# Recurrent, pooling and chunk-mixing branches merged, then a gated feed-forward block

A Trainium2 kernel in Tile, and a series of changes to it. Each change is traced through the code, then its result is given.

The kernel keeps 520 tokens as columns and eight feature blocks of 128 as tiles, and splits activations and weights into a float32r high part and remainder so that three matmuls per `k` and token half give nearly full precision. `run_jobs` walks a list of matmul jobs: it loads and splits weight chunks a few places ahead, accumulates each job in a two-bank PSUM tile, then calls `post` and whatever closures have fallen due by `now[0]`. The closures carry the recurrence, pooling and norm work on the vector, scalar and GpSimd engines between matmuls. Activations share the `NA` slots of tag `a`, and the framework derives every semaphore from tile accesses, with each engine's instructions kept, under `tc.manual_schedule()`, in the order in which the code writes them.

## The inputs

The reference program's inputs, by name, type and shape:

~~~text
x_prompt: float32 [1, 512, 1024]
x_sample: float32 [8, 1, 1024]
state_pool: float32 [1, 8, 15, 512]
state_rnn_conv: float32 [1, 8, 3, 1024]
state_rnn_h: float32 [1, 8, 1024]
state_ffn_conv: float32 [1, 8, 2, 3072]
norm1_g: float32 [1, 1024]
w_in: float32 [1, 1024, 6656]
pool_w: float32 [1, 4, 128, 128]
pool_scale: float32 [1, 512]
rnn_conv_w: float32 [1, 4, 1024]
rnn_conv_b: float32 [1, 1024]
lru_wa: float32 [1, 8, 128, 128]
lru_ba: float32 [1, 1024]
lru_wx: float32 [1, 8, 128, 128]
lru_bx: float32 [1, 1024]
lru_lambda: float32 [1, 1024]
chunk_vnorm_g: float32 [1, 512]
chunk_ws: float32 [1, 4, 128, 128]
chunk_bs: float32 [1, 4, 128]
w_pa: float32 [1, 512, 1024]
w_pb: float32 [1, 1024, 1024]
w_pc: float32 [1, 512, 1024]
w_o: float32 [1, 1024, 1024]
norm2_g: float32 [1, 1024]
ffn_wg: float32 [1, 1024, 3072]
ffn_wu: float32 [1, 1024, 3072]
ffn_conv_w: float32 [1, 3, 3072]
ffn_conv_b: float32 [1, 3072]
ffn_wd: float32 [1, 3072, 1024]
final_norm_g: float32 [1024]
~~~

## The kernel

This version passes the check below.

~~~python
from contextlib import ExitStack
import numpy as np
import concourse.bass as bass
import concourse.tile as tile
from concourse import mybir
from concourse._compat import with_exitstack
F32 = mybir.dt.float32
F32R = mybir.dt.float32r
BF16 = mybir.dt.bfloat16
AF = mybir.ActivationFunctionType
ALU = mybir.AluOpType
PSUM = bass.MemoryType.PSUM
P = 128
D = 1024
SEQ = 512
NS = 8
T = SEQ + NS
TH = T // 2
KD = D // P
DP = 512
DC = 512
FF = 3 * D
MF = FF // P
HALF = MF // 2
KW = 6
EPS = 1e-6
WINDOWS = (2, 4, 8, 16)
T_A, T_BX, T_BG, T_U, T_V, T_GA, T_GB, T_GC = 0, 4, 12, 20, 24, 28, 36, 44
_PARAMS = [
    ("g1", 8), ("rcw", 32), ("rcb", 8), ("ba", 8), ("bx", 8), ("lam", 8), ("psc", 4), ("gv", 4),
    ("g2", 8), ("fcw", 72), ("fcb", 24), ("gf", 8), ("ws0", 4), ("bs0", 4),
]
PCOL, _o = {}, 0
for _n, _c in _PARAMS:
    PCOL[_n] = (_o, _c)
    _o += _c
NPAR = _o
S_H, S_RC, S_FF, S_PL = 0, 64, 64 + 192, 64 + 192 + 384
NSTATE = S_PL + 480
@with_exitstack
def trunk_kernel(ctx: ExitStack, tc: tile.TileContext, t: dict, o: dict):
    nc = tc.nc
    v, s, g, te = nc.vector, nc.scalar, nc.gpsimd, nc.tensor
    const = ctx.enter_context(tc.tile_pool(name="const", bufs=1))
    wp = ctx.enter_context(tc.tile_pool(name="wp", bufs=2))
    ap_ = ctx.enter_context(tc.tile_pool(name="act", bufs=1))
    pp = ctx.enter_context(tc.tile_pool(name="pp", bufs=4, space=PSUM))
    ctx.enter_context(tc.manual_schedule())
    def A(name, dt=F32, w=T):
        return ap_.tile([P, 536], dt, name=name, tag="a", bufs=NA)[:, :w]
    def PS(name):
        return pp.tile([P, 2, 512], F32, name=name, tag="ps")
    def acc(ps):
        return ps[:, :, :TH]
    def two(x):
        return x.rearrange("p (h c) -> p h c", h=2)
    def f(x):
        return x.bitcast(F32)
    xT = [A(f"x{k}") for k in range(KD)]
    par = const.tile([P, NPAR], F32, name="par")
    nc.scalar.dma_start(par, t["par"])
    sts = const.tile([P, NSTATE], F32, name="sts")
    wsT = const.tile([P, 4, P], F32, name="wsT")
    bsb = const.tile([P, 4, P], F32, name="bsb")
    def pc(n, i=0, m=1):
        c = PCOL[n][0] + i
        return par[:, c:c + m]
    class Chunk:
        def __init__(self, src, nk, nt=1, tag="", size=1024):
            self.src, self.nk, self.nt, self.tag, self.size = src, nk, nt, tag, size
            self.n = nk * nt * P
        def load(self, parts=(0, None)):
            if not hasattr(self, "raw"):
                self.raw = wp.tile([P, self.size], F32, name="raw" + self.tag, bufs=2 if self.tag else RAW)
            q = slice(parts[0] * P, parts[1] * P if parts[1] else self.n)
            nc.sync.dma_start(self.raw[:, q], self.src[:, q])
        def high(self, parts=(0, None)):
            if not hasattr(self, "h"):
                self.h = wp.tile([P, self.size], F32R, name="wh" + self.tag, bufs=2 if self.tag else HS)
            q = slice(parts[0] * P, parts[1] * P if parts[1] else self.n)
            s.activation(self.h[:, q], self.raw[:, q], AF.Copy)
        def low(self, parts=(0, None)):
            if not hasattr(self, "l"):
                self.l = wp.tile([P, self.size], F32R, name="wl" + self.tag, bufs=2 if self.tag else LS)
            q = slice(parts[0] * P, parts[1] * P if parts[1] else self.n)
            v.tensor_sub(self.l[:, q], self.raw[:, q], f(self.h[:, q]))
        def w(self, k, a=0):
            c = (k * self.nt + a) * P
            return self.h[:, c:c + P], self.l[:, c:c + P]
    def mm(ps, w, x, first, last, halves=(0, 1)):
        ops = ((w[0], x[0]), (w[0], x[1]), (w[1], x[0]))
        for n, (ww, xx) in enumerate(ops):
            for h in halves:
                te.matmul(ps[:, h, :TH], ww, xx[:, h * TH:(h + 1) * TH],
                          start=first and n == 0, stop=last and n == 2)
    now = [0.0]
    later = []
    def after(n, fn):
        later.append((now[0] + n, len(later) + done[0], fn))
    done = [0]
    def run_later(until):
        while later and min(later)[0] <= until:
            e = min(later)
            later.remove(e)
            done[0] += 1
            e[2]()
    def chain(n, fns):
        for i, fn in enumerate(fns):
            if fn:
                after(n + i, fn)
    jobs, order = [], []
    def job(parts, post, pre=None, halves=(0, 1), mid=None):
        jobs.append((parts, post, pre, halves, mid))
        for c, _, _ in parts:
            if c not in order:
                order.append(c)
    def run_jobs():
        ahead = [(LOADS, "raw", Chunk.load), (HLEAD, "h", Chunk.high), (LLEAD, "l", Chunk.low)]
        at = [0] * 3
        for n0 in [0, *range(2, len(jobs))]:
            group = jobs[n0:n0 + (2 if n0 == 0 else 1)]
            for _, _, pre, _, _ in group:
                if pre:
                    pre()
            i = max(order.index(c) for parts, *_ in group for c, _, _ in parts)
            for n, (lead, what, fn) in enumerate(ahead):
                while at[n] <= min(i + lead, len(order) - 1):
                    if not hasattr(order[at[n]], what):
                        fn(order[at[n]])
                    at[n] += 1
            pss = [PS("pj") for _ in group]
            ops = [[(c, a, X, k) for c, a, X in parts for k in range(c.nk)] for parts, *_ in group]
            for n, each in enumerate(zip(*ops)):
                for (c, a, X, k), ps, (_, _, _, halves, mid) in zip(each, pss, group):
                    if mid and mid[0] == n:
                        mid[1]()
                    mm(ps, c.w(k, a), X(k), n == 0, n == len(ops[0]) - 1, halves)
            for ps, each, (_, post, _, halves, _) in zip(pss, ops, group):
                now[0] += len(each) / 8 * len(halves) / 2
                post(ps)
                run_later(now[0] + 1e-6)
        run_later(1e9)
    def win(i):
        return Chunk(t["w_in"][i], KD)
    c_lru = [Chunk(t["lru"][i], 4, 1, "q", 512) for i in range(4)]
    c_pw = Chunk(t["pool_w"], 4, 1, "q", 512)
    ones = const.tile([P, 1], F32, name="ones")
    g.memset(ones, 1.0)
    ident = const.tile([P, P], F32, name="ident")
    g.memset(ident, 1.0)
    g.affine_select(out=ident, in_=ident, compare_op=ALU.is_equal, fill=0.0, base=0,
                    pattern=[[-1, P]], channel_multiplier=1)
    onesr = const.tile([P, P], F32R, name="onesr")
    v.tensor_copy(onesr, ones.to_broadcast([P, P]))
    small = const.tile([P, 4 * 23 + 8 * 11 + 8 * 9 + 24 * 10 + 4 * 8], F32, name="small")
    so, views = 0, {}
    for n, a, b in (("pool", 4, 23), ("rc", 8, 11), ("h", 8, 9), ("ff", 24, 10), ("cv", 4, 8)):
        views[n] = small[:, so:so + a * b].rearrange("p (a b) -> p a b", b=b)
        so += a * b
    rc = const.tile([P, 16], F32, name="rc")
    hb = const.tile([P, 16], F32, name="hb")
    sp2 = const.tile([P, 8], F32, name="sp2")
    sc = [const.tile([P, 8], F32, name=f"sc{i}") for i in range(4)]
    rst = const.tile([P, 8, NS], F32, name="rst")
    fst = const.tile([P, MF, NS], F32, name="fst")
    cx = const.tile([P, MF, NS], F32, name="cx")
    rcs = sts[:, S_RC:S_FF].rearrange("p (j r b) -> p j r b", j=8, r=3)
    ffs = sts[:, S_FF:S_PL].rearrange("p (m r b) -> p m r b", m=MF, r=2)
    pls = sts[:, S_PL:].rearrange("p (g b r) -> p g b r", g=4, b=NS)
    h0s = sts[:, S_H:S_RC].rearrange("p (j b) -> p j b", b=NS)
    def state_conv(r, n, taps, st, w, b):
        bc = lambda q: q.unsqueeze(2).to_broadcast([P, n, NS])
        for i in range(taps):
            d = r if i == 0 else cx[:, :n]
            g.tensor_tensor(d, st[:, :, i, :], bc(pc(w, i * n, n)), op=ALU.mult)
            g.tensor_tensor(r, r, d if i else bc(pc(b, 0, n)), op=ALU.add)
    def constants():
        nc.sync.dma_start(sts, t["sts"])
        nc.sync.dma_start(wsT, t["wsT"])
        nc.sync.dma_start(bsb.rearrange("p g i -> p (g i)"), t["bs"].partition_broadcast(P))
        g.iota(rc, pattern=[[1, 16]], base=1, channel_multiplier=0, allow_small_or_imprecise_dtypes=True)
        g.affine_select(out=wsT, in_=wsT, compare_op=ALU.is_ge, fill=0.0, base=0,
                        pattern=[[0, 4], [1, P]], channel_multiplier=-1)
        state_conv(rst, 8, 3, rcs, "rcw", "rcb")
        state_conv(fst, MF, 2, ffs, "fcw", "fcb")
        nc.gpsimd.dma_start(o["pool_old"], t["state_pool"][:, 1:, :])
        nc.gpsimd.dma_start(o["rconv_old"], t["state_rnn_conv"][:, 1:, :])
        nc.gpsimd.dma_start(o["ffn_old"], t["state_ffn_conv"][:, 1:, :])
    def softplus():
        lam = pc("lam", 0, 8)
        v.reciprocal(rc, rc)
        v.tensor_scalar_mul(hb, par[:, PCOL["ba"][0]:PCOL["ba"][0] + 16], 0.5)
        v.tensor_scalar_mul(sc[0], lam, -1.0)
        v.tensor_tensor(sc[1], sc[0], lam, op=ALU.max)
        s.activation(sc[2], sc[1], AF.Exp, scale=-1.0)
        v.tensor_scalar_add(sc[1], sc[2], 2.0)
        v.reciprocal(sc[3], sc[1])
        v.tensor_mul(sc[1], sc[2], sc[3])
        v.tensor_mul(sc[2], sc[1], sc[1])
        v.tensor_scalar(sc[3], sc[2], 1.0 / 17, 1.0 / 15, op0=ALU.mult, op1=ALU.add)
        for n in (13, 11, 9, 7, 5, 3, 1):
            v.tensor_mul(sc[3], sc[3], sc[2])
            v.tensor_scalar_add(sc[3], sc[3], 1.0 / n)
        v.tensor_mul(sc[3], sc[3], sc[1])
        v.tensor_scalar(sc[0], sc[0], 0.0, 2.0, op0=ALU.max, op1=ALU.mult)
        v.scalar_tensor_tensor(sp2, sc[3], 4.0, sc[0], op0=ALU.mult, op1=ALU.add)
    def hilo(x, name):
        h, l = A(name + "h", F32R), A(name + "l", F32R)
        s.activation(h, x, AF.Copy)
        v.tensor_sub(l, x, f(h))
        return h, l
    def hilos(xs, names):
        r = [(A(n + "h", F32R), A(n + "l", F32R)) for n in names]
        for x, (h, _) in zip(xs, r):
            s.activation(h, x, AF.Copy)
        for x, (h, l) in zip(xs, r):
            v.tensor_sub(l, x, f(h))
        return r
    def hilo_scaled(x, sc_, name):
        h, l = A(name + "h", F32R), A(name + "l", F32R)
        s.activation(h, x, AF.Copy, scale=sc_)
        v.scalar_tensor_tensor(l, x, sc_, f(h), op0=ALU.mult, op1=ALU.subtract)
        return h, l
    def square_add(a, x, name):
        q = A(name)
        s.activation(q, x, AF.Square)
        if a is None:
            return q
        v.tensor_add(a, a, q)
        return a
    def rstd_small(sums, d, name, c0=0, n=5, m=T // 5):
        ps = PS(name + "p")[:m, 0, :n]
        for i, sm in enumerate(sums):
            for q in range(n):
                te.matmul(ps[:, q:q + 1], sm[:, c0 + q * m:c0 + q * m + m], ones,
                          start=i + q == 0, stop=i == len(sums) - 1 and q == n - 1)
        w = [const.tile([P, 8], F32, name=f"{name}{i}")[:m, :n] for i in range(3)]
        rh, rl = [const.tile([P, 8], F32R, name=f"{name}{i}")[:m, :n] for i in "hl"]
        dg = [A(f"{name}d{i}", F32R)[:m, :n * m] for i in range(2)]
        def diag(i, x):
            v.tensor_tensor(dg[i].rearrange("p (n m) -> p n m", n=n), ident[:m, :m].unsqueeze(1).to_broadcast([m, n, m]),
                            f(x).unsqueeze(2).to_broadcast([m, n, m]), op=ALU.mult)
        v.tensor_scalar(w[0], ps, 1.0 / d, EPS, op0=ALU.mult, op1=ALU.add)
        s.activation(w[1], w[0], AF.Sqrt)
        with nc.allow_low_precision(reason="the second part makes up for it"):
            v.reciprocal(rh, w[1])
        v.tensor_mul(w[2], f(rh), f(rh))
        v.tensor_mul(w[2], w[2], w[0])
        diag(0, rh)
        v.tensor_scalar(w[2], w[2], -0.5, 0.5, op0=ALU.mult, op1=ALU.add)
        v.tensor_mul(rl, w[2], f(rh))
        diag(1, rl)
        return dg, m, n * m
    def rstd_psum(r, name):
        r, m, tot = r
        ps = PS(name + "b")
        for i, dg in enumerate(r):
            for h in range(tot // TH):
                te.matmul(ps[:, h, :TH], onesr[:m, :], dg[:, h * TH:(h + 1) * TH], start=i == 0, stop=i == 1)
        return ps
    def rstd_bcast(r, name):
        out = A(name + "r")
        s.activation(two(out), acc(rstd_psum(r, name)), AF.Copy)
        return out
    xg, xn, rs1 = [], [], []
    first = [win(T_BX + j) for j in range(8)]
    order += first[:2]
    sq1 = [None]
    def norm1_sums():
        for k in range(KD):
            sq1[0] = square_add(sq1[0], xT[k], f"xq{k}")
    def norm1_apply(ks):
        ys = [A(f"xs{k}") for k in ks]
        for y, k in zip(ys, ks):
            v.scalar_tensor_tensor(y, xT[k], pc("g1", k), rs1[0], op0=ALU.mult, op1=ALU.mult)
        xn.extend(hilos(ys, [f"xn{k}_" for k in ks]))
    hs = [None] * 8
    def lru(j, ext):
        d = {}
        def conv():
            y = A(f"bc{j}")
            d["bc"] = y
            s.activation(y[:, :SEQ], ext[:, 0:SEQ], AF.Identity, scale=pc("rcw", j), bias=pc("rcb", j))
            for r in range(1, 4):
                v.scalar_tensor_tensor(y[:, :SEQ], ext[:, r:r + SEQ], pc("rcw", 8 * r + j), y[:, :SEQ],
                                       op0=ALU.mult, op1=ALU.add)
            v.scalar_tensor_tensor(y[:, SEQ:], ext[:, 3 + SEQ:], pc("rcw", 24 + j), rst[:, j, :],
                                   op0=ALU.mult, op1=ALU.add)
            if j % 2 == 0:
                c_lru[j // 2].load()
        def split():
            d["x"] = hilo(d["bc"], f"bc{j}_")
            if j % 2 == 0:
                c_lru[j // 2].high()
                c_lru[j // 2].low()
        def gates():
            for n, off in (("r", 0), ("i", 8)):
                ps = PS("lru")
                mm(ps, c_lru[j // 2].w(2 * (j % 2) + off // 8), d["x"], True, True)
                y = A(f"{n}{j}")
                s.activation(two(y), acc(ps), AF.Tanh, scale=0.5, bias=hb[:, off + j:off + j + 1])
                d[n] = y
            th = d["r"]
            s.activation(th, th, AF.Tanh, scale=sp2[:, j:j + 1], bias=sp2[:, j:j + 1])
        def decay():
            th, u = d["r"], d["i"]
            v.scalar_tensor_tensor(u, u, 1.0, d["bc"], op0=ALU.add, op1=ALU.mult)
            q = A(f"q{j}")
            d["q"] = q
            g.tensor_scalar(th, th, 0.0, None, op0=ALU.max)
            g.tensor_scalar(q, th, 1.0, None, op0=ALU.add)
        def recip0():
            v.reciprocal(d["q"][:, :TH], d["q"][:, :TH])
        def recip1():
            v.reciprocal(d["q"][:, TH:], d["q"][:, TH:])
        def coef():
            q, u, th = d["q"], d["i"], d["r"]
            v.tensor_mul(u, u, q)
            v.tensor_mul(q, q, th)
            g.tensor_scalar(q, q, -2.0, 1.0, op0=ALU.mult, op1=ALU.add)
            roots.append((th, scan))
            if j % 2:
                for x, _ in roots:
                    s.activation(x, x, AF.Sqrt)
                chain(1, [fn for _, fn in roots])
                roots.clear()
        def scan():
            a, b, sq = d["q"], d["i"], d["r"]
            v.tensor_mul(b, b, sq)
            h = A(f"h{j}")
            hs[j] = h
            v.tensor_tensor_scan(h[:, :SEQ], a[:, :SEQ], b[:, :SEQ], 0.0, op0=ALU.mult, op1=ALU.add)
            v.tensor_mul(h[:, SEQ:], a[:, SEQ:], h0s[:, j, :])
            v.tensor_add(h[:, SEQ:], h[:, SEQ:], b[:, SEQ:])
            v.tensor_copy(views["h"][:, j, :], h[:, SEQ - 1:])
        return conv, split, None, gates, decay, recip0, recip1, coef
    roots = []
    held = {}
    def bx_raw(j, ps):
        ext = A(f"bx{j}", w=3 + T)
        g.memset(ext[:, :3], 0.0)
        s.activation(two(ext[:, 3:]), acc(ps), AF.Copy)
        held[j] = ext
    def bx_post(j, ps=None):
        if ps is None:
            ext = held.pop(j)
            v.tensor_mul(ext[:, 3:], ext[:, 3:], rs1[0])
        else:
            ext = A(f"bx{j}", w=3 + T)
            g.memset(ext[:, :3], 0.0)
            v.tensor_mul(two(ext[:, 3:]), acc(ps), two(rs1[0]))
        v.tensor_copy(views["rc"][:, j, :], ext[:, SEQ:])
        chain(max(0, int(LRU0 + LRUS * j) - now[0]), lru(j, ext))
    def bx_job(j):
        def post(ps):
            if j < 5:
                bx_raw(j, ps)
            else:
                bx_post(j, ps)
            if j == 0:
                norm1_sums()
            elif j == 3:
                rs1.append(rstd_small([sq1[0]], D, "n1"))
            elif j >= 4:
                if j == 4:
                    rs1[0] = rstd_bcast(rs1[0], "n1")
                if j < 7:
                    norm1_apply(range(3 * j - 12, min(3 * j - 9, 8)))
                after(RAWLAG, lambda: bx_post(j - 4))
                if j == 7:
                    after(RAWLAG + 0.5, lambda: bx_post(4))
        job([(first[j], 0, lambda k: xg[k])], post)
    for j in range(8):
        bx_job(j)
    ya = [None] * 4
    pd = [None] * 4
    merged = [None] * 8
    def pool_post(gi, ps):
        w = WINDOWS[gi]
        n = 15 + SEQ
        a = A(f"a{gi}", w=15 + T)
        g.memset(a[:, :15], 0.0)
        s.activation(two(a[:, 15:]), acc(ps), AF.Copy)
        x = A(f"pd{gi}")
        st = x[:, SEQ:]
        d = {}
        def sums():
            g.tensor_copy(views["pool"][:, gi, :], a[:, SEQ:])
            v.tensor_reduce(st, pls[:, gi, :, 16 - w:], axis=mybir.AxisListType.X, op=ALU.add)
            cur, k = a, 1
            while k < w:
                y = A(f"ps{gi}_{k}", w=n)
                lo = 2 * k - 1
                g.tensor_add(y[:, lo:n], cur[:, lo:n], cur[:, lo - k:n - k])
                cur, k = y, 2 * k
            d["cur"] = cur
        def means():
            cur = d["cur"]
            v.tensor_add(st, st, a[:, 15 + SEQ:])
            v.scalar_tensor_tensor(st, st, 1.0 / w, a[:, 15 + SEQ:], op0=ALU.mult, op1=ALU.subtract)
            v.scalar_tensor_tensor(x[:, :SEQ], cur[:, 15:n], 1.0 / w, a[:, 15:n], op0=ALU.mult, op1=ALU.subtract)
            v.tensor_mul(x[:, :w - 1], cur[:, 15:14 + w], rc[:, :w - 1])
            v.tensor_sub(x[:, :w - 1], x[:, :w - 1], a[:, 15:14 + w])
        def split():
            pd[gi] = hilo(x, f"pd{gi}_")
        def out():
            ps = PS("po")
            mm(ps, c_pw.w(gi), pd[gi], True, True)
            h, l = A(f"ya{gi}h", F32R), A(f"ya{gi}l", F32R)
            s.activation(two(h), acc(ps), AF.Copy, scale=pc("psc", gi))
            v.scalar_tensor_tensor(two(l), acc(ps), pc("psc", gi), two(f(h)), op0=ALU.mult, op1=ALU.subtract)
            ya[gi] = (h, l)
        chain(1, [sums, means, split, None, out])
    def pool_w():
        c_pw.load()
        c_pw.high()
        c_pw.low()
    ga = {}
    def a_job(gi):
        job([(win(T_A + gi), 0, lambda k: xn[k])], lambda ps, gi=gi: pool_post(gi, ps), pool_w if gi == 0 else None)
    def gate_jobs(i0, js, gt):
        for j in js:
            def post(ps, j=j):
                y = A("gt")
                s.activation(two(y), acc(ps), AF.Tanh, scale=0.5)
                gt[j] = y
            job([(win(i0 + j), 0, lambda k: xn[k])], post)
    def merge_jobs(c, i, X, gt, first):
        for a in range(2):
            def post(ps, j=2 * i + a):
                y = gt.pop(j)
                v.scalar_tensor_tensor(two(y), two(y), 1.0, acc(ps), op0=ALU.add, op1=ALU.mult)
                if first:
                    merged[j] = y
                else:
                    v.tensor_add(merged[j], merged[j], y)
            job([(c, a, lambda k: X[k])], post)
    def branch(i0, src, X, gt, n, lead, first):
        cs = [Chunk(src[i], 4, 2) for i in range(4)]
        gate_jobs(i0, range(n, n + lead), gt)
        for i in range(4):
            gate_jobs(i0, range(n + lead + 2 * i, min(8, n + lead + 2 * i + 2)), gt)
            merge_jobs(cs[i], i, X, gt, first)
    for gi in range(4):
        a_job(gi)
        gate_jobs(T_GA, range(sum(GA[:gi]), sum(GA[:gi + 1])), ga)
    branch(T_GA, t["w_pa"], ya, ga, sum(GA), GLEAD, True)
    vt = [None] * 4
    vst = [None]
    vtok = [None] * 4
    yc = [None] * 4
    mix = {}
    us = {}
    def v_post(k, ps):
        vt[k] = A(f"v{k}")
        s.activation(two(vt[k]), acc(ps), AF.Gelu_apprx_tanh)
        vst[0] = square_add(vst[0], vt[k], f"vq{k}")
    def vnorm_a():
        vst[0] = rstd_small([vst[0]], DC, "nv")
    def vnorm_b():
        r = rstd_bcast(vst[0], "nv")
        for k in range(4):
            v.scalar_tensor_tensor(vt[k], vt[k], pc("gv", k), r, op0=ALU.mult, op1=ALU.mult)
            v.tensor_copy(views["cv"][:, k, :], vt[k][:, SEQ:])
    def vtrans(c):
        ps = PS("vt")
        for k in range(4):
            te.transpose(ps[:, 0, k * P:(k + 1) * P], vt[k][:, c * P:(c + 1) * P], ident)
        vtok[c] = A(f"vtok{c}", w=512)
        s.activation(vtok[c], ps[:, 0, :], AF.Copy)
    def vmix(k):
        ps = PS("vm")
        for c in range(4):
            te.matmul(ps[:, 0, c * P:(c + 1) * P], vtok[c][:, k * P:(k + 1) * P], wsT[:, k, :], start=True, stop=True)
        m = A(f"mix{k}")
        v.tensor_tensor(m[:, :SEQ].rearrange("p (c i) -> p c i", c=4), ps[:, 0, :].rearrange("p (c i) -> p c i", c=4),
                        bsb[:, k:k + 1, :].to_broadcast([P, 4, P]), op=ALU.add)
        v.tensor_scalar(m[:, SEQ:], vt[k][:, SEQ:], pc("ws0", k), pc("bs0", k), op0=ALU.mult, op1=ALU.add)
        v.tensor_mul(us[k], us[k], m)
    def u_post(k, ps):
        us[k] = A(f"u{k}")
        s.activation(two(us[k]), acc(ps), AF.Gelu_apprx_tanh)
    def yc_split(k):
        yc[k] = hilo(us[k], f"yc{k}_")
    def v_last(ps):
        v_post(3, ps)
        chain(1, [
            vnorm_a, None, vnorm_b, None, lambda: (vtrans(0), vtrans(1)), lambda: (vtrans(2), vtrans(3)),
            lambda: (vmix(0), vmix(1)), lambda: (vmix(2), vmix(3), yc_split(0), yc_split(1)),
            lambda: (yc_split(2), yc_split(3)),
        ])
    for k in range(4):
        job([(win(T_V + k), 0, lambda k: xn[k])], v_last if k == 3 else lambda ps, k=k: v_post(k, ps))
    for k in range(4):
        job([(win(T_U + k), 0, lambda k: xn[k])], lambda ps, k=k: u_post(k, ps))
    branch(T_GC, t["w_pc"], yc, {}, 0, CLEAD, False)
    yb = [None] * 8
    mg = [None] * 8
    gb = {}
    def bg_post(j, ps):
        y = A(f"bg{j}")
        s.activation(two(y), acc(ps), AF.Gelu_apprx_tanh)
        v.tensor_mul(y, y, hs[j])
        yb[j] = hilo(y, f"yb{j}_")
    def pb_post(j, ps):
        y = gb[j]
        v.scalar_tensor_tensor(two(y), two(y), 1.0, acc(ps), op0=ALU.add, op1=ALU.mult)
        v.tensor_add(y, y, merged[j])
        mg[j] = hilo_scaled(y, 0.5, f"mg{j}_")
    for j in range(8):
        job([(win(T_BG + j), 0, lambda k: xn[k])], lambda ps, j=j: bg_post(j, ps))
    gate_jobs(T_GB, range(8), gb)
    for j in range(8):
        job([(Chunk(t["w_pb"][j], KD), 0, lambda k: yb[k])], lambda ps, j=j: pb_post(j, ps))
    xg2 = [None] * 8
    x1 = xT
    st2 = [None]
    def wo_post(j, ps):
        v.tensor_add(two(x1[j]), acc(ps), two(x1[j]))
        xg2[j] = hilo_scaled(x1[j], pc("g2", j), f"x1{j}_")
        st2[0] = square_add(st2[0], x1[j], f"x1q{j}")
    for j in range(8):
        job([(Chunk(t["w_o"][j], KD), 0, lambda k: mg[k])], lambda ps, j=j: wo_post(j, ps))
    rs2 = [None]
    st3 = [None, None]
    root = const.tile([P, 1], F32, name="root")
    fy = {}
    def fg_post(m, ps):
        ext = A(f"fg{m}", w=2 + T)
        g.memset(ext[:, :2], 0.0)
        if rs2[0] is None:
            s.activation(two(ext[:, 2:]), acc(ps), AF.Copy)
            return ext
        v.tensor_mul(two(ext[:, 2:]), acc(ps), two(rs2[0]))
        fg_rest(m, ext)
    def fg_rest(m, ext):
        v.tensor_copy(views["ff"][:, m, :], ext[:, SEQ:])
        y = A(f"fc{m}")
        s.activation(y[:, :SEQ], ext[:, :SEQ], AF.Identity, scale=pc("fcw", m), bias=pc("fcb", m))
        for r in range(1, 3):
            v.scalar_tensor_tensor(y[:, :SEQ], ext[:, r:r + SEQ], pc("fcw", r * MF + m), y[:, :SEQ],
                                   op0=ALU.mult, op1=ALU.add)
        v.scalar_tensor_tensor(y[:, SEQ:], ext[:, 2 + SEQ:], pc("fcw", 2 * MF + m), fst[:, m, :],
                               op0=ALU.mult, op1=ALU.add)
        s.activation(y, y, AF.Gelu_apprx_tanh)
        v.tensor_mul(y, y, rs2[0])
        fy[m] = y
    def g_post(m, ps):
        ext = fg_post(m, ps)
        if m == 0:
            held[0] = ext
            n2[0] = rstd_small([st2[0]], D, "n2")
        elif m == 1:
            rs2[0] = rstd_bcast(n2[0], "n2")
            for i, x in enumerate((held.pop(0), ext)):
                v.tensor_mul(x[:, 2:], x[:, 2:], rs2[0])
                fg_rest(i, x)
    n2 = [None]
    hh = [None] * MF
    def u2_post(m, ps):
        y = fy.pop(m)
        v.tensor_mul(two(y), acc(ps), two(y))
        hh[m] = hilo(y, f"h{m}_")
    def dn_post(p, j, ps, halves):
        if len(halves) == 2:
            v.tensor_add(two(x1[j]), acc(ps), two(x1[j]))
            if p == 1:
                if j == 0:
                    nc.scalar.dma_start(o["small"], small)
                    s.activation(root, ones, AF.Sqrt)
                st3[0] = square_add(st3[0], x1[j], f"x2q{j}")
            return
        h = halves[0]
        c = slice(h * TH, h * TH + TH)
        v.tensor_add(x1[j][:, c], ps[:, h, :TH], x1[j][:, c])
        q = A(f"x2q{j}{h}")
        v.tensor_mul(q[:, c], x1[j][:, c], x1[j][:, c])
        if j < 7:
            v.tensor_add(st3[0][:, c], st3[0][:, c], q[:, c])
        else:
            st3[1] = q
            if h == 1:
                last(1, sums(1))
    def sums(h):
        return rstd_small([st3[0], st3[1]], D, f"n3{h}", h * TH, 4, TH // 4)
    def last(h, r):
        ps = rstd_psum(r, f"n3{h}")
        c = slice(h * TH, h * TH + TH)
        for i, (j0, n) in enumerate(YG):
            y = A(f"y{h}{j0}", w=n * TH).rearrange("p (n c) -> p n c", n=n)
            for j in range(j0, j0 + n):
                v.scalar_tensor_tensor(y[:, j - j0, :], x1[j][:, c], pc("gf", j), ps[:, 0, :TH],
                                       op0=ALU.mult, op1=ALU.mult)
            (nc.sync if i % 2 == 0 else nc.scalar).dma_start(o["y"][:, j0:j0 + n, c], y)
    for p in range(2):
        for i in range(HALF // 2):
            for m in (p * HALF + 2 * i, p * HALF + 2 * i + 1):
                job([(Chunk(t["wg"][m], KD), 0, lambda k: xg2[k])], lambda ps, m=m: g_post(m, ps))
            for m in (p * HALF + 2 * i, p * HALF + 2 * i + 1):
                job([(Chunk(t["wu"][m], KD), 0, lambda k: xg2[k])], lambda ps, m=m: u2_post(m, ps))
        cs = [[(Chunk(t["wd"][p, j, q], KW), 0, lambda k, o=p * HALF + q * KW: hh[o + k]) for q in range(2)]
              for j in range(8)]
        n = 8 if p == 0 else 6
        for js, halves in ((range(n), (0, 1)), (range(n, 8), (0,)), (range(n, 8), (1,))):
            for j in js:
                mid = (TAIL, lambda: n2.append(sums(0))) if halves == (1,) and j == 6 else None
                mid = (0, lambda: last(0, n2.pop())) if halves == (1,) and j == 7 else mid
                job(cs[j], lambda ps, p=p, j=j, halves=halves: dn_post(p, j, ps, halves), None, halves, mid)
    warm = const.tile([P, 1], F32, name="warm")
    s.activation(warm, ones, AF.Gelu_apprx_tanh)
    wz = const.tile([P, 512], BF16, name="wz")
    v.memset(wz, 0.0)
    ps = PS("warm")
    for _ in range(WARM):
        te.matmul(ps[:, 0, :], wz[:, :P], wz, start=True, stop=True)
    c0, c1 = order[:2]
    for k in range(KD):
        nc.sync.dma_start(xT[k], t["x"][:, k, :])
        if k % 2 == 0:
            c0.load((k, k + 2))
            c1.load((k, k + 2))
    for k in range(KD):
        h, l = A(f"xg{k}_h", F32R), A(f"xg{k}_l", F32R)
        s.activation(h, xT[k], AF.Copy, scale=pc("g1", k))
        if k % 2 == 0:
            for c in (c0, c1):
                c.high((k, k + 2))
        v.scalar_tensor_tensor(l, xT[k], pc("g1", k), f(h), op0=ALU.mult, op1=ALU.subtract)
        if k % 2 == 0:
            for c in (c0, c1):
                c.low((k, k + 2))
        xg.append((h, l))
    after(1, constants)
    after(4, softplus)
    run_jobs()
NA, RAW, HS, LS, LOADS, HLEAD, LLEAD = 60, 4, 5, 4, 3, 3, 2
LRU0, LRUS, GLEAD, CLEAD = 8, 3.25, 6, 4
TAIL = 4
WARM = 9
YG = ((0, 1), (1, 2), (3, 2), (5, 2), (7, 1))
GA = (1, 1, 0, 0)
RAWLAG = 1
_SMALL = 4 * 23 + 8 * 11 + 8 * 9 + 24 * 10 + 4 * 8
_OUTS = {
    "y": (P, KD, T), "small": (P, _SMALL), "pool_old": (NS, 14, DP), "rconv_old": (NS, 2, D), "ffn_old": (NS, 1, FF),
}
def _layout(w):
    w = {k: np.asarray(a) for k, a in w.items()}
    con = np.ascontiguousarray
    def feat(a):
        return np.moveaxis(a.reshape(*a.shape[:-1], -1, P), -1, 0)
    def cols(a, nk, cw):
        n = a.shape[1] // cw
        return con(a.reshape(nk, P, n, cw).transpose(2, 1, 0, 3).reshape(n, P, nk * cw))
    x = np.concatenate([w["x_prompt"][0], w["x_sample"][:, 0]], 0)
    r = {"x": con(x.T.reshape(KD, P, T).transpose(1, 0, 2))}
    r["w_in"] = cols(w["w_in"][0], KD, P)
    r["w_pa"] = cols(w["w_pa"][0], 4, 2 * P)
    r["w_pb"] = cols(w["w_pb"][0], KD, P)
    r["w_pc"] = cols(w["w_pc"][0], 4, 2 * P)
    r["w_o"] = cols(w["w_o"][0], KD, P)
    r["wg"] = cols(w["ffn_wg"][0], KD, P)
    r["wu"] = cols(w["ffn_wu"][0], KD, P)
    wd = w["ffn_wd"][0].reshape(2, 2, KW, P, 8, P)
    r["wd"] = con(wd.transpose(0, 4, 1, 3, 2, 5).reshape(2, 8, 2, P, KW * P))
    lru = np.stack([w["lru_wa"][0], w["lru_wx"][0]])
    r["lru"] = con(lru.reshape(2, 4, 2, P, P).transpose(1, 3, 2, 0, 4).reshape(4, P, 512))
    r["pool_w"] = con(w["pool_w"][0].transpose(1, 0, 2).reshape(P, 512))
    r["wsT"] = con(w["chunk_ws"][0].transpose(2, 0, 1))
    r["bs"] = con(w["chunk_bs"][0].reshape(512))
    spread = lambda a: np.broadcast_to(a[None], (P, 4))
    r["par"] = con(np.concatenate([
        feat(w["norm1_g"][0]), feat(w["rnn_conv_w"][0]).reshape(P, 32), feat(w["rnn_conv_b"][0]),
        feat(w["lru_ba"][0]), feat(w["lru_bx"][0]), feat(w["lru_lambda"][0]), feat(w["pool_scale"][0]),
        feat(w["chunk_vnorm_g"][0]), feat(w["norm2_g"][0]), feat(w["ffn_conv_w"][0]).reshape(P, 72),
        feat(w["ffn_conv_b"][0]), feat(w["final_norm_g"]), spread(w["chunk_ws"][0][:, 0, 0]),
        spread(w["chunk_bs"][0][:, 0]),
    ], 1))
    sp, sr, sh, sf = (w[n][0] for n in ("state_pool", "state_rnn_conv", "state_rnn_h", "state_ffn_conv"))
    r["sts"] = con(np.concatenate([
        feat(sh).transpose(0, 2, 1).reshape(P, 64), feat(sr).transpose(0, 3, 2, 1).reshape(P, 192),
        feat(sf).transpose(0, 3, 2, 1).reshape(P, 384), feat(sp).transpose(0, 3, 1, 2).reshape(P, 480),
    ], 1))
    r["state_pool"], r["state_rnn_conv"], r["state_ffn_conv"] = con(sp), con(sr), con(sf)
    return r
def _results(r):
    y = r["y"].transpose(2, 1, 0).reshape(T, D)
    out, so = {}, 0
    for n, a, b in (("pool", 4, 23), ("rc", 8, 11), ("h", 8, 9), ("ff", 24, 10), ("cv", 4, 8)):
        q = r["small"][:, so:so + a * b].reshape(P, a, b)
        out[n] = q.transpose(2, 1, 0).reshape(b, a * P)
        so += a * b
    def state(n, rows, old):
        q = out[n]
        new = np.concatenate([r[old], q[rows:, None, :]], 1) if old else q[rows:]
        return q[None, None, :rows], new[None]
    pool = state("pool", 15, "pool_old")
    rconv = state("rc", 3, "rconv_old")
    ffn = state("ff", 2, "ffn_old")
    con = np.ascontiguousarray
    return tuple(con(a) for a in (
        y[None, :SEQ], y[SEQ:, None], *pool, *rconv, out["h"][None, :1], out["h"][None, 1:], *ffn,
        out["cv"][None, :, None, :],
    ))
def kernel(**inputs):
    import concourse.bacc as _bacc
    import concourse.tile as _tile
    from concourse.bass_utils import run_bass_kernel_spmd as _run
    nc = _bacc.Bacc("TRN2", target_bir_lowering=False, num_devices=1)
    arrays = {f"in_{n}": a for n, a in _layout(inputs).items()}
    t = {n[3:]: nc.dram_tensor(n, a.shape, F32, kind="ExternalInput").ap() for n, a in arrays.items()}
    o = {n: nc.dram_tensor(f"out_{n}", shape, F32, kind="ExternalOutput").ap() for n, shape in _OUTS.items()}
    with _tile.TileContext(nc) as tc:
        trunk_kernel(tc, t, o)
    r = _run(nc, [arrays], core_ids=[0])
    return _results({n: r.results[0][f"out_{n}"] for n in _OUTS})
~~~

## The check

Each version is built for the chip and then run in the instruction-level simulator with its race detector on. The run must end, and the outputs must be finite and agree with the reference within bounds. A version can fail by a data race (a PSUM bank conflict among them), a semaphore race, a deadlock, NaN or inf, wrong values, a read of memory that it has not written, or a refusal by the build. The simulator fills memory that was never written with NaN and refuses most reads of bytes that still belong to an earlier tile. Tile gives a tile its slot at its first write; tiles of one tag take their slots in the order in which the code first writes them, while other ready work may be reordered; a deadlock over slots is found when the kernel is built.

## Change 1, to the kernel above

~~~diff
--- before.py
+++ after.py
@@ -158,8 +158,7 @@
         views[n] = small[:, so:so + a * b].rearrange("p (a b) -> p a b", b=b)
         so += a * b
     rc = const.tile([P, 16], F32, name="rc")
-    hb = const.tile([P, 16], F32, name="hb")
-    sp2 = const.tile([P, 8], F32, name="sp2")
+    sp4 = const.tile([P, 8], F32, name="sp4")
     sc = [const.tile([P, 8], F32, name=f"sc{i}") for i in range(4)]
     rst = const.tile([P, 8, NS], F32, name="rst")
     fst = const.tile([P, MF, NS], F32, name="fst")
@@ -189,7 +188,6 @@
     def softplus():
         lam = pc("lam", 0, 8)
         v.reciprocal(rc, rc)
-        v.tensor_scalar_mul(hb, par[:, PCOL["ba"][0]:PCOL["ba"][0] + 16], 0.5)
         v.tensor_scalar_mul(sc[0], lam, -1.0)
         v.tensor_tensor(sc[1], sc[0], lam, op=ALU.max)
         s.activation(sc[2], sc[1], AF.Exp, scale=-1.0)
@@ -202,8 +200,8 @@
             v.tensor_mul(sc[3], sc[3], sc[2])
             v.tensor_scalar_add(sc[3], sc[3], 1.0 / n)
         v.tensor_mul(sc[3], sc[3], sc[1])
-        v.tensor_scalar(sc[0], sc[0], 0.0, 2.0, op0=ALU.max, op1=ALU.mult)
-        v.scalar_tensor_tensor(sp2, sc[3], 4.0, sc[0], op0=ALU.mult, op1=ALU.add)
+        v.tensor_scalar(sc[0], sc[0], 0.0, 4.0, op0=ALU.max, op1=ALU.mult)
+        v.scalar_tensor_tensor(sp4, sc[3], 8.0, sc[0], op0=ALU.mult, op1=ALU.add)
     def hilo(x, name):
         h, l = A(name + "h", F32R), A(name + "l", F32R)
         s.activation(h, x, AF.Copy)
@@ -298,16 +296,15 @@
                 ps = PS("lru")
                 mm(ps, c_lru[j // 2].w(2 * (j % 2) + off // 8), d["x"], True, True)
                 y = A(f"{n}{j}")
-                s.activation(two(y), acc(ps), AF.Tanh, scale=0.5, bias=hb[:, off + j:off + j + 1])
+                s.activation(two(y), acc(ps), AF.Sigmoid, bias=pc("bx" if off else "ba", j))
                 d[n] = y
             th = d["r"]
-            s.activation(th, th, AF.Tanh, scale=sp2[:, j:j + 1], bias=sp2[:, j:j + 1])
+            s.activation(th, th, AF.Tanh, scale=sp4[:, j:j + 1])
         def decay():
             th, u = d["r"], d["i"]
-            v.scalar_tensor_tensor(u, u, 1.0, d["bc"], op0=ALU.add, op1=ALU.mult)
+            v.scalar_tensor_tensor(u, u, 2.0, d["bc"], op0=ALU.mult, op1=ALU.mult)
             q = A(f"q{j}")
             d["q"] = q
-            g.tensor_scalar(th, th, 0.0, None, op0=ALU.max)
             g.tensor_scalar(q, th, 1.0, None, op0=ALU.add)
         def recip0():
             v.reciprocal(d["q"][:, :TH], d["q"][:, :TH])
@@ -422,14 +419,14 @@
         for j in js:
             def post(ps, j=j):
                 y = A("gt")
-                s.activation(two(y), acc(ps), AF.Tanh, scale=0.5)
+                s.activation(two(y), acc(ps), AF.Sigmoid)
                 gt[j] = y
             job([(win(i0 + j), 0, lambda k: xn[k])], post)
     def merge_jobs(c, i, X, gt, first):
         for a in range(2):
             def post(ps, j=2 * i + a):
                 y = gt.pop(j)
-                v.scalar_tensor_tensor(two(y), two(y), 1.0, acc(ps), op0=ALU.add, op1=ALU.mult)
+                v.tensor_mul(two(y), acc(ps), two(y))
                 if first:
                     merged[j] = y
                 else:
@@ -504,9 +501,9 @@
         yb[j] = hilo(y, f"yb{j}_")
     def pb_post(j, ps):
         y = gb[j]
-        v.scalar_tensor_tensor(two(y), two(y), 1.0, acc(ps), op0=ALU.add, op1=ALU.mult)
+        v.tensor_mul(two(y), acc(ps), two(y))
         v.tensor_add(y, y, merged[j])
-        mg[j] = hilo_scaled(y, 0.5, f"mg{j}_")
+        mg[j] = hilo(y, f"mg{j}_")
     for j in range(8):
         job([(win(T_BG + j), 0, lambda k: xn[k])], lambda ps, j=j: bg_post(j, ps))
     gate_jobs(T_GB, range(8), gb)
@@ -607,7 +604,7 @@
                 mid = (0, lambda: last(0, n2.pop())) if halves == (1,) and j == 7 else mid
                 job(cs[j], lambda ps, p=p, j=j, halves=halves: dn_post(p, j, ps, halves), None, halves, mid)
     warm = const.tile([P, 1], F32, name="warm")
-    s.activation(warm, ones, AF.Gelu_apprx_tanh)
+    s.activation(warm, ones, AF.Exp)
     wz = const.tile([P, 512], BF16, name="wz")
     v.memset(wz, 0.0)
     ps = PS("warm")
@@ -634,7 +631,7 @@
     after(4, softplus)
     run_jobs()
 NA, RAW, HS, LS, LOADS, HLEAD, LLEAD = 60, 4, 5, 4, 3, 3, 2
-LRU0, LRUS, GLEAD, CLEAD = 8, 3.25, 6, 4
+LRU0, LRUS, GLEAD, CLEAD = 8, 3.4, 6, 4
 TAIL = 4
 WARM = 9
 YG = ((0, 1), (1, 2), (3, 2), (5, 2), (7, 1))
~~~

The change replaces the tanh-based gates with `AF.Sigmoid`, folds the factors of two into `sp4`, `decay` and `pb_post`, drops the clamp of `th` at zero, warms up with `AF.Exp`, and raises `LRUS` to 3.4. Two things are to be checked: whether `th` stays non-negative up to the `AF.Sqrt` in `coef`, and whether the 60 slots of tag `a` suffice under the later `lru` chains.

`sc[2]` is the exponential of minus `|lam|`, above zero, and `sc[3]` is built from it by products and sums of positive terms. `sp4` adds eight times `sc[3]` to a value clamped at 0, so it is positive. The sigmoid gives `d["r"]` no less than 0, and `scale=sp4[:, j:j + 1]` comes without a bias, so the tanh returns a non-negative `th`. `decay` and `coef` only read `th` before the `AF.Sqrt`. The factors of two agree: `u` becomes twice the sigmoid times `bc`, and every gate is now a plain sigmoid.

An eight-`k` job adds 1 to `now[0]`, and the last V job ends at 28. The chains of `j` 6 and 7 start at 28 and 31. At 35 `vmix(0)` finds 8 `x`, 16 `xn`, 8 `merged`, 6 `h`, 6 `r`/`i`/`q`, 4 `v`, 4 `u`, 4 `vtok` and 3 gates: 59. `mix0` is the 60th and ends before `mix1`. At 34 `vtok3` also makes 60, and `h5` follows the last use of `r5`. No first write waits for later code.

Verdict: it passes the check.

Result: the version passed the check.

## Change 2, on top of change 1

~~~diff
--- before.py
+++ after.py
@@ -236,7 +236,7 @@
         rh, rl = [const.tile([P, 8], F32R, name=f"{name}{i}")[:m, :n] for i in "hl"]
         dg = [A(f"{name}d{i}", F32R)[:m, :n * m] for i in range(2)]
         def diag(i, x):
-            v.tensor_tensor(dg[i].rearrange("p (n m) -> p n m", n=n), ident[:m, :m].unsqueeze(1).to_broadcast([m, n, m]),
+            (g, v)[i].tensor_tensor(dg[i].rearrange("p (n m) -> p n m", n=n), ident[:m, :m].unsqueeze(1).to_broadcast([m, n, m]),
                             f(x).unsqueeze(2).to_broadcast([m, n, m]), op=ALU.mult)
         v.tensor_scalar(w[0], ps, 1.0 / d, EPS, op0=ALU.mult, op1=ALU.add)
         s.activation(w[1], w[0], AF.Sqrt)
@@ -482,7 +482,7 @@
     def v_last(ps):
         v_post(3, ps)
         chain(1, [
-            vnorm_a, None, vnorm_b, None, lambda: (vtrans(0), vtrans(1)), lambda: (vtrans(2), vtrans(3)),
+            vnorm_a, None, vnorm_b, None, None, lambda: (vtrans(0), vtrans(1)), lambda: (vtrans(2), vtrans(3)),
             lambda: (vmix(0), vmix(1)), lambda: (vmix(2), vmix(3), yc_split(0), yc_split(1)),
             lambda: (yc_split(2), yc_split(3)),
         ])
~~~

The change moves the first `diag` product in `rstd_small` from the vector engine to GpSimd and adds one empty step before the `vtrans` calls in `v_last`. Two things are to be checked: whether every `yc[k]` is set before the first merge job of the `T_GC` branch is emitted, and whether `dg[0]` is completely written by GpSimd before the matmuls of `rstd_psum` read it.

`v_last` runs at step 28 of `now[0]`, so its chain puts the `vtrans` pairs at 34 and 35, the `vmix` pairs at 36 and 37, and the last `yc_split` at 38. The first merge job follows T_GC gate 5, whose `run_later` at 38 comes first, so every `yc[k]` is set. `dg[0]` is one GpSimd instruction on SBUF operands, and the tracked write makes the matmuls wait for its completion.

What decides is tag `a` at step 36. Held are 8 `x`, 16 `xn`, 8 `merged`, 6 `h`, 6 `r`/`i`/`q` of `j` 6 and 7, 4 `v`, 4 `u`, 4 `vtok` and, with gate 3 just written, 4 gates: 60 of 60.

`mix0` needs a 61st, so the vector engine stops there. The `vm` tiles of `vmix(0)` to `vmix(2)` and gate 4's `pj`, whose `gt` queues behind `mix0`, fill the four PSUM slots. `vmix(3)` gets none, so the `vtok` tiles are never finished with. Gates wait for merges that need `yc`, and `raw` slots wait for `low` on the stopped vector engine. The circle is closed.

Verdict: it deadlocks.

Result: the version deadlocked.

~~~text
DeadlockException: Deadlock detected!
Tile raw_3203 (needed by I-3204, InstDMACopy from kernel.py::76) is waiting for a slot of tag 'raw' (without tag= or offset=, a tile's tag is its name) of pool 'wp' (bufs=4); all of that tag's slots are held by raw_2907, raw_2983, raw_3067, raw_3137.
[cut]
~~~

## Change 3, on top of change 1

~~~diff
--- before.py
+++ after.py
@@ -236,15 +236,15 @@
         rh, rl = [const.tile([P, 8], F32R, name=f"{name}{i}")[:m, :n] for i in "hl"]
         dg = [A(f"{name}d{i}", F32R)[:m, :n * m] for i in range(2)]
         def diag(i, x):
-            v.tensor_tensor(dg[i].rearrange("p (n m) -> p n m", n=n), ident[:m, :m].unsqueeze(1).to_broadcast([m, n, m]),
+            (g, v)[i].tensor_tensor(dg[i].rearrange("p (n m) -> p n m", n=n), ident[:m, :m].unsqueeze(1).to_broadcast([m, n, m]),
                             f(x).unsqueeze(2).to_broadcast([m, n, m]), op=ALU.mult)
         v.tensor_scalar(w[0], ps, 1.0 / d, EPS, op0=ALU.mult, op1=ALU.add)
         s.activation(w[1], w[0], AF.Sqrt)
         with nc.allow_low_precision(reason="the second part makes up for it"):
             v.reciprocal(rh, w[1])
+        diag(0, rh)
         v.tensor_mul(w[2], f(rh), f(rh))
         v.tensor_mul(w[2], w[2], w[0])
-        diag(0, rh)
         v.tensor_scalar(w[2], w[2], -0.5, 0.5, op0=ALU.mult, op1=ALU.add)
         v.tensor_mul(rl, w[2], f(rh))
         diag(1, rl)
@@ -630,10 +630,10 @@
     after(1, constants)
     after(4, softplus)
     run_jobs()
-NA, RAW, HS, LS, LOADS, HLEAD, LLEAD = 60, 4, 5, 4, 3, 3, 2
-LRU0, LRUS, GLEAD, CLEAD = 8, 3.4, 6, 4
+NA, RAW, HS, LS, LOADS, HLEAD, LLEAD = 61, 4, 5, 4, 3, 3, 2
+LRU0, LRUS, GLEAD, CLEAD = 8, 3.25, 6, 4
 TAIL = 4
-WARM = 9
+WARM = 8
 YG = ((0, 1), (1, 2), (3, 2), (5, 2), (7, 1))
 GA = (1, 1, 0, 0)
 RAWLAG = 1
~~~

The change issues the first `diag` product on GpSimd directly after `rh` is computed, raises `NA` to 61, returns `LRUS` to 3.25 and lowers `WARM` to 8. Two things are to be checked: whether 61 slots of tag `a` fit in SBUF beside the `const` and `wp` pools, and whether `rh` and `dg[0]` are ordered correctly between the vector engine, GpSimd and the tensor engine.

A tile of tag `a` is 536 words, 2,144 bytes per partition, so 61 take 130,784. In `wp` the tags `raw`, `wh` and `wl` hold 4 + 5 + 4 tiles of 4,096 bytes and the `q` tags six of 2,048: 65,536. The `const` tiles, each padded to 32 bytes, sum to 16,448, of which `sts` is 4,480 and the 25 small norm tiles 800. Together that is 212,768. The Trainium skill's page on SBUF leaves about 208 KiB per partition after the descriptor scratch, so the pools fit. The slots also suffice: at step 35 of `now[0]`, `mix0` joins 59 live tiles, 60 of 61.

`rh` is written once, by `v.reciprocal(rh, w[1])`. The GpSimd product and `v.tensor_mul(w[2], f(rh), f(rh))` both only read it, so they may overlap. `diag(0, rh)` stands after the reciprocal, and its tracked read waits for that write. It alone writes `dg[0]`, while the vector engine writes `dg[1]` from `rl`. The matmuls in `rstd_psum` read both tiles and wait for each producer. GpSimd touches only SBUF here.

Verdict: it passes the check.

Result: the version passed the check.

## Change 4, to the kernel above

~~~diff
--- before.py
+++ after.py
@@ -117,28 +117,26 @@
     def run_jobs():
         ahead = [(LOADS, "raw", Chunk.load), (HLEAD, "h", Chunk.high), (LLEAD, "l", Chunk.low)]
         at = [0] * 3
-        for n0 in [0, *range(2, len(jobs))]:
-            group = jobs[n0:n0 + (2 if n0 == 0 else 1)]
-            for _, _, pre, _, _ in group:
-                if pre:
-                    pre()
-            i = max(order.index(c) for parts, *_ in group for c, _, _ in parts)
+        for parts, post, pre, halves, mid in jobs:
+            if pre:
+                pre()
+            i = max(order.index(c) for c, _, _ in parts)
             for n, (lead, what, fn) in enumerate(ahead):
                 while at[n] <= min(i + lead, len(order) - 1):
                     if not hasattr(order[at[n]], what):
                         fn(order[at[n]])
                     at[n] += 1
-            pss = [PS("pj") for _ in group]
-            ops = [[(c, a, X, k) for c, a, X in parts for k in range(c.nk)] for parts, *_ in group]
-            for n, each in enumerate(zip(*ops)):
-                for (c, a, X, k), ps, (_, _, _, halves, mid) in zip(each, pss, group):
+            ps = PS("pj")
+            n, tot = 0, sum(c.nk for c, _, _ in parts)
+            for c, a, X in parts:
+                for k in range(c.nk):
                     if mid and mid[0] == n:
                         mid[1]()
-                    mm(ps, c.w(k, a), X(k), n == 0, n == len(ops[0]) - 1, halves)
-            for ps, each, (_, post, _, halves, _) in zip(pss, ops, group):
-                now[0] += len(each) / 8 * len(halves) / 2
-                post(ps)
-                run_later(now[0] + 1e-6)
+                    mm(ps, c.w(k, a), X(k), n == 0, n == tot - 1, halves)
+                    n += 1
+            now[0] += tot / 8 * len(halves) / 2
+            post(ps)
+            run_later(now[0] + 1e-6)
         run_later(1e9)
     def win(i):
         return Chunk(t["w_in"][i], KD)
~~~

The change makes `run_jobs` issue every job singly, where the first two jobs previously had their matmuls interleaved. Two things are to be checked: whether the `raw`, `h` and `l` tiles of each chunk are written before its job's matmuls and in an order their slots allow, and whether `n` and `tot` place the start flag, stop flag and `mid` call correctly in jobs with two parts.

The start-up code writes `raw`, `h` and `l` of chunks 0 and 1, and `hasattr` skips them later. For each job the `while` loops stand before its matmuls. With one part at index `i`, loads and `high` reach `i + 3` and `low` reaches `i + 2`. When `raw` of `i + 3` is loaded, `low` has been issued through `i + 1`, so two of 4 `raw` slots are pending. Four of 5 `h` and three of 4 `l` are live. A two-part job advances the index by 2: three `raw`, five `h` and four `l`, still within `RAW`, `HS` and `LS`. The last four chunks, kept for the second half, need four `h` and four `l`, with nothing left to load.

A `wd` job has two chunks of 6, so `tot` is 12 and `n` runs 0 to 11 across both. Only `n == 0` starts and only `n == tot - 1` stops, and each half has its own PSUM bank. `mid` fires before product 4 of job 6, after half 0 of job 7 has set `st3[1]`, and before product 0 of job 7. `now[0]` advances by the same amount per job.

Verdict: it passes the check.

Result: the version passed the check.

## Change 5, on top of change 3

~~~diff
--- before.py
+++ after.py
@@ -482,7 +482,7 @@
     def v_last(ps):
         v_post(3, ps)
         chain(1, [
-            vnorm_a, None, vnorm_b, None, lambda: (vtrans(0), vtrans(1)), lambda: (vtrans(2), vtrans(3)),
+            vnorm_a, vnorm_b, None, lambda: (vtrans(0), vtrans(1)), lambda: (vtrans(2), vtrans(3)),
             lambda: (vmix(0), vmix(1)), lambda: (vmix(2), vmix(3), yc_split(0), yc_split(1)),
             lambda: (yc_split(2), yc_split(3)),
         ])
@@ -501,9 +501,9 @@
         yb[j] = hilo(y, f"yb{j}_")
     def pb_post(j, ps):
         y = gb[j]
-        v.tensor_mul(two(y), acc(ps), two(y))
+        v.scalar_tensor_tensor(two(y), two(y), 1.0, acc(ps), op0=ALU.add, op1=ALU.mult)
         v.tensor_add(y, y, merged[j])
-        mg[j] = hilo(y, f"mg{j}_")
+        mg[j] = hilo_scaled(y, 0.5, f"mg{j}_")
     for j in range(8):
         job([(win(T_BG + j), 0, lambda k: xn[k])], lambda ps, j=j: bg_post(j, ps))
     gate_jobs(T_GB, range(8), gb)
@@ -571,7 +571,7 @@
         c = slice(h * TH, h * TH + TH)
         v.tensor_add(x1[j][:, c], ps[:, h, :TH], x1[j][:, c])
         q = A(f"x2q{j}{h}")
-        v.tensor_mul(q[:, c], x1[j][:, c], x1[j][:, c])
+        s.activation(q[:, c], x1[j][:, c], AF.Square)
         if j < 7:
             v.tensor_add(st3[0][:, c], st3[0][:, c], q[:, c])
         else:
~~~

The change runs `vnorm_b` one step after `vnorm_a`, makes `pb_post` add one to the gate and scale by 0.5, and squares the half-width tail on the scalar engine. Two things are to be checked: whether each `us[k]` and normalized `vt[k]` exists when `vmix` and `vtrans` use it, and whether `gb[j]` and `merged[j]` carry the scaling that `pb_post` assumes.

`v_last` runs at step 28 of `now[0]`, so `vnorm_a` falls at 29, `vnorm_b` at 30, the `vtrans` pairs at 32 and 33, and the `vmix` pairs at 34 and 35. `vnorm_b` rewrites `vt[k]` two steps before the first transpose. The four U jobs end at 29 to 32, so `us[3]` exists before `vmix(0)`. This place holds. The `AF.Square` in the half-width tail computes the same product as the multiply.

In the version it starts from, `gate_jobs` writes `s.activation(two(y), acc(ps), AF.Sigmoid)`, so `gb[j]` is already the sigmoid. `merge_jobs` multiplies by it directly, so `merged[j]` carries no factor of two. `pb_post` now forms (sigmoid + 1) times `acc(ps)`, adds `merged[j]`, and `hilo_scaled(y, 0.5, ...)` halves the sum. The two merged branches arrive at half weight, and the third is weighted by (1 + sigmoid)/2, which lies between a half and one.

`mg` feeds the `w_o` jobs, so `x1`, both parts of `y` and the feed-forward conv state are wrong. The pooling, recurrent and `cv` states are taken before it.

Verdict: it gives wrong values.

Result: the version gave wrong values.

~~~text
output 0 (1, 512, 1024): relative error 3.093e-01 (under 2e-2 is asked for); farthest at (0, 126, 507): -2.5097131729125977 for -4.193009853363037
output 1 (8, 1, 1024): relative error 2.731e-01 (under 2e-2 is asked for); farthest at (2, 0, 855): 0.1371464729309082 for 1.2013869285583496
output 2 (1, 1, 15, 512): relative error 4.409e-07 (under 2e-2 is asked for); farthest at (0, 0, 5, 401): -1.5335428714752197 for -1.53354012966156
output 3 (1, 8, 15, 512): relative error 1.143e-07 (under 2e-2 is asked for); farthest at (0, 3, 14, 13): 2.1021311283111572 for 2.102133274078369
output 4 (1, 1, 3, 1024): relative error 4.343e-07 (under 2e-2 is asked for); farthest at (0, 0, 0, 206): -2.8797824382781982 for -2.87978458404541
[cut]
~~~

## Change 6, on top of change 4

~~~diff
--- before.py
+++ after.py
@@ -6,7 +6,6 @@
 from concourse._compat import with_exitstack
 F32 = mybir.dt.float32
 F32R = mybir.dt.float32r
-BF16 = mybir.dt.bfloat16
 AF = mybir.ActivationFunctionType
 ALU = mybir.AluOpType
 PSUM = bass.MemoryType.PSUM
@@ -305,8 +304,8 @@
             v.scalar_tensor_tensor(u, u, 1.0, d["bc"], op0=ALU.add, op1=ALU.mult)
             q = A(f"q{j}")
             d["q"] = q
-            g.tensor_scalar(th, th, 0.0, None, op0=ALU.max)
-            g.tensor_scalar(q, th, 1.0, None, op0=ALU.add)
+            v.tensor_scalar(th, th, 0.0, None, op0=ALU.max)
+            s.activation(q, th, AF.Identity, bias=ones)
         def recip0():
             v.reciprocal(d["q"][:, :TH], d["q"][:, :TH])
         def recip1():
@@ -315,7 +314,7 @@
             q, u, th = d["q"], d["i"], d["r"]
             v.tensor_mul(u, u, q)
             v.tensor_mul(q, q, th)
-            g.tensor_scalar(q, q, -2.0, 1.0, op0=ALU.mult, op1=ALU.add)
+            v.tensor_scalar(q, q, -2.0, 1.0, op0=ALU.mult, op1=ALU.add)
             roots.append((th, scan))
             if j % 2:
                 for x, _ in roots:
@@ -351,22 +350,22 @@
         chain(max(0, int(LRU0 + LRUS * j) - now[0]), lru(j, ext))
     def bx_job(j):
         def post(ps):
-            if j < 5:
+            if j < 4:
                 bx_raw(j, ps)
+            if j == 0:
+                norm1_sums()
+            elif j == 1:
+                pass
+            elif j == 2:
+                rs1.append(rstd_small([sq1[0]], D, "n1"))
+            elif j == 3:
+                rs1[0] = rstd_bcast(rs1[0], "n1")
+                norm1_apply((0, 1))
             else:
                 bx_post(j, ps)
-            if j == 0:
-                norm1_sums()
-            elif j == 3:
-                rs1.append(rstd_small([sq1[0]], D, "n1"))
-            elif j >= 4:
-                if j == 4:
-                    rs1[0] = rstd_bcast(rs1[0], "n1")
                 if j < 7:
-                    norm1_apply(range(3 * j - 12, min(3 * j - 9, 8)))
-                after(RAWLAG, lambda: bx_post(j - 4))
-                if j == 7:
-                    after(RAWLAG + 0.5, lambda: bx_post(4))
+                    norm1_apply((2 * j - 6, 2 * j - 5))
+                after(1, lambda: bx_post(j - 4))
         job([(first[j], 0, lambda k: xg[k])], post)
     for j in range(8):
         bx_job(j)
@@ -408,7 +407,7 @@
             s.activation(two(h), acc(ps), AF.Copy, scale=pc("psc", gi))
             v.scalar_tensor_tensor(two(l), acc(ps), pc("psc", gi), two(f(h)), op0=ALU.mult, op1=ALU.subtract)
             ya[gi] = (h, l)
-        chain(1, [sums, means, split, None, out])
+        chain(1, [sums, split, None, out])
     def pool_w():
         c_pw.load()
         c_pw.high()
@@ -441,8 +440,8 @@
             merge_jobs(cs[i], i, X, gt, first)
     for gi in range(4):
         a_job(gi)
-        gate_jobs(T_GA, range(sum(GA[:gi]), sum(GA[:gi + 1])), ga)
-    branch(T_GA, t["w_pa"], ya, ga, sum(GA), GLEAD, True)
+        gate_jobs(T_GA, range(GA * gi, GA * gi + GA), ga)
+    branch(T_GA, t["w_pa"], ya, ga, 4 * GA, GLEAD, True)
     vt = [None] * 4
     vst = [None]
     vtok = [None] * 4
@@ -483,7 +482,7 @@
     def v_last(ps):
         v_post(3, ps)
         chain(1, [
-            vnorm_a, None, vnorm_b, None, lambda: (vtrans(0), vtrans(1)), lambda: (vtrans(2), vtrans(3)),
+            vnorm_a, vnorm_b, None, lambda: (vtrans(0), vtrans(1)), lambda: (vtrans(2), vtrans(3)),
             lambda: (vmix(0), vmix(1)), lambda: (vmix(2), vmix(3), yc_split(0), yc_split(1)),
             lambda: (yc_split(2), yc_split(3)),
         ])
@@ -572,7 +571,7 @@
         c = slice(h * TH, h * TH + TH)
         v.tensor_add(x1[j][:, c], ps[:, h, :TH], x1[j][:, c])
         q = A(f"x2q{j}{h}")
-        v.tensor_mul(q[:, c], x1[j][:, c], x1[j][:, c])
+        s.activation(q[:, c], x1[j][:, c], AF.Square)
         if j < 7:
             v.tensor_add(st3[0][:, c], st3[0][:, c], q[:, c])
         else:
@@ -584,12 +583,9 @@
     def last(h, r):
         ps = rstd_psum(r, f"n3{h}")
         c = slice(h * TH, h * TH + TH)
-        for i, (j0, n) in enumerate(YG):
-            y = A(f"y{h}{j0}", w=n * TH).rearrange("p (n c) -> p n c", n=n)
-            for j in range(j0, j0 + n):
-                v.scalar_tensor_tensor(y[:, j - j0, :], x1[j][:, c], pc("gf", j), ps[:, 0, :TH],
-                                       op0=ALU.mult, op1=ALU.mult)
-            (nc.sync if i % 2 == 0 else nc.scalar).dma_start(o["y"][:, j0:j0 + n, c], y)
+        for j in range(8):
+            v.scalar_tensor_tensor(x1[j][:, c], x1[j][:, c], pc("gf", j), ps[:, 0, :TH], op0=ALU.mult, op1=ALU.mult)
+            (nc.sync if j % 2 == 0 else nc.scalar).dma_start(o["y"][:, j, c], x1[j][:, c])
     for p in range(2):
         for i in range(HALF // 2):
             for m in (p * HALF + 2 * i, p * HALF + 2 * i + 1):
@@ -604,40 +600,23 @@
                 mid = (TAIL, lambda: n2.append(sums(0))) if halves == (1,) and j == 6 else None
                 mid = (0, lambda: last(0, n2.pop())) if halves == (1,) and j == 7 else mid
                 job(cs[j], lambda ps, p=p, j=j, halves=halves: dn_post(p, j, ps, halves), None, halves, mid)
-    warm = const.tile([P, 1], F32, name="warm")
-    s.activation(warm, ones, AF.Gelu_apprx_tanh)
-    wz = const.tile([P, 512], BF16, name="wz")
-    v.memset(wz, 0.0)
-    ps = PS("warm")
-    for _ in range(WARM):
-        te.matmul(ps[:, 0, :], wz[:, :P], wz, start=True, stop=True)
-    c0, c1 = order[:2]
+    c0 = order[0]
     for k in range(KD):
-        nc.sync.dma_start(xT[k], t["x"][:, k, :])
         if k % 2 == 0:
             c0.load((k, k + 2))
-            c1.load((k, k + 2))
+        nc.sync.dma_start(xT[k], t["x"][:, k, :])
+    order[1].load()
     for k in range(KD):
-        h, l = A(f"xg{k}_h", F32R), A(f"xg{k}_l", F32R)
-        s.activation(h, xT[k], AF.Copy, scale=pc("g1", k))
         if k % 2 == 0:
-            for c in (c0, c1):
-                c.high((k, k + 2))
-        v.scalar_tensor_tensor(l, xT[k], pc("g1", k), f(h), op0=ALU.mult, op1=ALU.subtract)
-        if k % 2 == 0:
-            for c in (c0, c1):
-                c.low((k, k + 2))
-        xg.append((h, l))
+            c0.high((k, k + 2))
+            c0.low((k, k + 2))
+        xg.append(hilo_scaled(xT[k], pc("g1", k), f"xg{k}_"))
     after(1, constants)
     after(4, softplus)
     run_jobs()
 NA, RAW, HS, LS, LOADS, HLEAD, LLEAD = 60, 4, 5, 4, 3, 3, 2
-LRU0, LRUS, GLEAD, CLEAD = 8, 3.25, 6, 4
+LRU0, LRUS, GA, GLEAD, CLEAD = 8, 3, 1, 3, 4
 TAIL = 4
-WARM = 9
-YG = ((0, 1), (1, 2), (3, 2), (5, 2), (7, 1))
-GA = (1, 1, 0, 0)
-RAWLAG = 1
 _SMALL = 4 * 23 + 8 * 11 + 8 * 9 + 24 * 10 + 4 * 8
 _OUTS = {
     "y": (P, KD, T), "small": (P, _SMALL), "pool_old": (NS, 14, DP), "rconv_old": (NS, 2, D), "ffn_old": (NS, 1, FF),
~~~

The change reworks the start-up loads, removes the warm-up, reschedules the first norm, alters the `pool_post` and `v_last` chains, moves several operations between engines, and scales the output in place. Two things are to be checked: whether the in-place writes to `x1[j]` in `last` follow every other read of those columns, and whether `x` in `pool_post` is fully written before `split` reads it.

`last(0, ...)` runs as `mid` before the first product of the final half-1 job, after every half-0 `dn_post` has been written. Those and the earlier full-width ones hold the last additions to `x1[j][:, c]` and the squares for the first half. The remaining `dn_post` uses the other columns, and `last(1, ...)` follows its square. The tracked reads make the in-place vector writes wait for the scalar engine's squares, and each output DMA follows its own write. This place holds.

In `pool_post`, `x` is the tile `pd0` for `gi` 0. Of `x`, `sums` writes only `st`, which is `x[:, SEQ:]`, eight columns, and that first write gives the tile its slot. The 512 columns `x[:, :SEQ]` are written only in `means`. The chain is now `chain(1, [sums, split, None, out])`, so `means` is defined and never called.

`split` calls `hilo(x, f"pd{gi}_")`, whose `s.activation(h, x, AF.Copy)` reads all 520 columns. Columns 0 to 511 were never written for `pd0`, in a slot of a tag that earlier tiles have used. The simulator refuses that read; a chip would pool stale data.

Verdict: it reads memory that it has not written, or goes out of bounds.

Result: the version read memory that it had not written, or went out of bounds.

~~~text
RuntimeError: Attempt to read data for sbuf tensor pd0_857 (id: 138) accessed memory that's potentially conflicting with
  - xs2_566 (line 49, id: 99)
~~~
